# A change to a kernel

A Trainium2 kernel in Tile for eight cores. Each change is traced through the code before it is run; then its result is given, and at the end why.

## The inputs

From the reference program:

~~~python
D_MODEL = 1024
BATCH = 1
SEQ = 512
DEPTH = 1
D_MIX = D_MODEL
ATT_WIDTH = D_MIX // 2
HGRN_WIDTH = D_MIX - ATT_WIDTH
ATT_HEADS = 4
ATT_VDIM = ATT_WIDTH // ATT_HEADS
ATT_QKDIM = ATT_VDIM // 2
HGRN_HEADS = 4
HGRN_VDIM = HGRN_WIDTH // HGRN_HEADS
HGRN_EXPAND = 128
HGRN_FDIM = HGRN_HEADS * HGRN_EXPAND
N_GROUPS = 4
EXPERTS_PER_GROUP = 8
TOP_K = 2
D_EXPERT = 512
ROPE_THETA = 10000.0
NORM_EPS = 1e-6
SUBLN_EPS = 1e-5
Q_BLOCK = 128
CHUNK = 64
IN_COLS = 3 * ATT_WIDTH + 3 * HGRN_FDIM + 2 * HGRN_WIDTH
kernel_name = 'hymba_diffattn_hgrn2_hmoe_encoder'
_drawn_inputs = setup_float32
def setup_float32(seed: int = 0) -> dict:
    key = jax.random.key(0)
    ks = jax.random.split(key, 20)
    f32 = jnp.float32
    nrm = lambda k, shp, s: jax.random.normal(k, shp, f32) * s
    L, D, G, E, F = DEPTH, D_MODEL, N_GROUPS, EXPERTS_PER_GROUP, D_EXPERT
    return {
        'x': nrm(ks[0], (BATCH, SEQ, D), 1.0),
        'w_in': nrm(ks[1], (L, D, IN_COLS), D ** -0.5),
        'w_out': nrm(ks[2], (L, D_MIX, D), D_MIX ** -0.5),
        'g_mix': 1.0 + nrm(ks[3], (L, D), 0.02),
        'lam_params': nrm(ks[4], (L, 4, ATT_QKDIM), 0.1),
        'subln_g': 1.0 + nrm(ks[5], (L, ATT_VDIM), 0.02),
        'hgrn_gnorm_g': 1.0 + nrm(ks[6], (L, HGRN_VDIM), 0.02),
        'hgrn_lb': nrm(ks[7], (2, L + 1, HGRN_FDIM), 0.1),
        'g_ffn': 1.0 + nrm(ks[8], (L, D), 0.02),
        'w_gr': nrm(ks[9], (L, D, G), D ** -0.5),
        'b_gr': nrm(ks[10], (L, G), 0.01),
        'w_er': nrm(ks[11], (L, G, D, E), D ** -0.5),
        'b_er': nrm(ks[12], (L, G, E), 0.01),
        'w_gate': nrm(ks[13], (L, G, E, D, F), D ** -0.5),
        'w_up': nrm(ks[14], (L, G, E, D, F), D ** -0.5),
        'w_down': nrm(ks[15], (L, G, E, F, D), F ** -0.5),
        'g_final': 1.0 + nrm(ks[16], (D,), 0.02),
    }
def setup_float32(seed=0):
    import zlib
    import numpy as np
    out = dict(_drawn_inputs(seed))
    spreads = {}
    factors = {'lam_params': 91.472,
     'subln_g': 8.564,
     'hgrn_gnorm_g': 12.247,
     'hgrn_lb': 6.718,
     'b_gr': 24.059,
     'b_er': 19.931,
     'g_final': 23.401,
     'g_ffn': 5.352}
    for name, (base, spread) in spreads.items():
        noise = np.random.default_rng([zlib.crc32(name.encode()), seed]).standard_normal(out[name].shape)
        drawn = base * np.exp(spread * noise) if base else spread * noise
        out[name] = __import__('jax').numpy.asarray(drawn.astype(out[name].dtype))
    for name, factor in factors.items():
        out[name] = (out[name] * factor).astype(out[name].dtype)
    return out
def setup_inputs():
    return {k: jnp.asarray(v).astype(jnp.bfloat16) for k, v in setup_float32(0).items()}
~~~

## The kernel

This version passes the check below. Parts that the changes do not touch are left out, as marked.

~~~python
import numpy as np
import ml_dtypes
import concourse.bass as bass
from concourse import mybir
F32 = mybir.dt.float32
BF = mybir.dt.bfloat16
I32 = mybir.dt.int32
OP = mybir.AluOpType
AF = mybir.ActivationFunctionType
AX = mybir.AxisListType
ALL = [list(range(8))]
LAMBDA_INIT = 0.8 - 0.6
def input_shard_spec():
    ax = ("core_a", "core_b", "hbm")
    return {
        "w_gate": (None, None, ax, None, None),
        "w_up": (None, None, ax, None, None),
        "w_down": (None, None, ax, None, None),
    }
def host_tables():
    T, half = 512, 32
    eye = np.eye(128, dtype=np.float32)
    flip = eye[::-1].copy()
    ji = np.stack([eye, flip])
    perm = np.zeros((128, 128), np.float32)
# ... lines 26 to 30 left out
    ang = (np.arange(T, dtype=np.float32)[:, None] * inv[None, :]).astype(np.float32).astype(np.float64)
    rows = np.arange(128) % 32
    cos = np.cos(ang).T[rows].astype(np.float32)
    sin = np.sin(ang).T[rows].astype(np.float32)
    cs = np.stack([cos, sin], axis=1)
    cs = np.stack([cs, cs[:, :, ::-1]])
# ... lines 37 to 39 left out
    m16 = np.tile(m16, (1, 4))
    tri = (s < t).astype(np.float32)
    slot = 1024 * (np.arange(256) // 64) + np.arange(256) % 64 + 1.0
    slot2 = np.arange(128) % 64 + 1.0
    x7 = np.concatenate([np.arange(7), 64.0 * (np.arange(7) + 1)])
    slots = np.tile(np.concatenate([slot, slot2, x7]).astype(np.float32), (128, 1))
# ... lines 46 to 61 left out
    pair = np.tile(np.eye(64, dtype=np.float32), (2, 2))
    pair16 = np.tile(np.eye(16, dtype=np.float32), (8, 4))
# ... lines 64 to 66 left out
    bfc = np.concatenate([tri, cone, eye, sel.reshape(128, 64), cid, own.reshape(128, 256)], axis=1).astype(ml_dtypes.bfloat16)
    return dict(
        place=place.reshape(8, 128, 256).astype(ml_dtypes.bfloat16),
        ji16=ji.astype(ml_dtypes.bfloat16), ji32=np.concatenate([ji, fl], axis=2), cs=np.ascontiguousarray(cs),
        pair=np.concatenate([pair, pair16, slots], axis=1), f32c=np.concatenate([eye, perm], axis=1), m16=m16, bfc=bfc,
    )
def kernel(tc, ins, outs):
    nc = tc.nc
    out = outs[0]
    tabs = host_tables()
    D = {k: nc.inline_tensor(np.ascontiguousarray(v), name="tab_" + k) for k, v in tabs.items()}
    x = ins["x"][0]
    w_in = ins["w_in"][0]
    w_out = ins["w_out"][0]
    pid = nc.partition_id()
    head = pid // 2
    dr = pid % 2
    with (
        tc.tile_pool(name="wts", bufs=1) as wp,
        tc.tile_pool(name="keep", bufs=1) as kp,
        tc.tile_pool(name="ps", bufs=8, space=bass.MemoryType.PSUM) as pp,
    ):
        fp = tc.tile_pool(name="front", bufs=1)
        fpc = fp
        fp = fp.__enter__()
        xt = fp.tile([128, 4, 1024], BF, name="xt", tag="xt", bufs=1)
        win = fp.tile([128, 8, 640], BF, name="win")
        def bank(dt=F32):
            n = 512 if dt == F32 else 1024
            return pp.tile([128, n], dt, tag="b", name="bank")
        ji16 = kp.tile([128, 128], BF, name="ji16")
        ji32 = kp.tile([128, 130], F32, name="ji32")
        gmix = kp.tile([128, 8], BF, name="gmix")
        gmixf = kp.tile([128, 8], F32, name="gmixf")
        load = nc.sync.dma_start
        load(out=gmix[:], in_=ins["g_mix"][0].rearrange("(k p) -> p k", p=128))
        f32c = kp.tile([128, 256], F32, name="f32c")
        load(out=f32c[:], in_=D["f32c"][:, :])
        identf, perm = f32c[:, 0:128], f32c[:, 128:256]
        bfc = kp.tile([128, 720], BF, name="bfc")
        load(out=bfc[:], in_=D["bfc"][:, :])
        tri, identb = bfc[:, 0:128], bfc[:, 256:384]
        cone, cid = bfc[0:2, 128:256], bfc[0:2, 448:464]
        sel = bfc[:, 384:448].rearrange("p (o f) -> p o f", o=2)
        own = bfc[:, 464:720].rearrange("p (i o f) -> p i o f", i=2, o=2)
        for i in range(4):
            row = dr * (3 - 2 * i) + i
            load(out=xt[:, i, :], in_=x[bass.ds(row * 128, 128), :])
            if i == 0:
                load(out=ji16[:], in_=D["ji16"][bass.ds(dr, 1)].rearrange("o p f -> (o p) f"))
        wv = w_in.rearrange("(k p) c -> p k c", p=128)
        HF, HQ, QK, VH = 0, 128, 256, 384
        load(out=win[:, :, HF:HF + 128], in_=wv[:, :, bass.ds(dr * 512 + head * 128 + 2048, 128)])
        load(out=win[:, :, HQ:HQ + 128], in_=wv[:, :, bass.ds(head * 128 + 1536, 128)])
        load(out=ji32[:], in_=D["ji32"][bass.ds(dr, 1)].rearrange("o p f -> (o p) f"))
        load(out=win[:, :, QK:QK + 64], in_=wv[:, :, bass.ds(head * 128 + dr * 64, 64)])
        load(out=win[:, :, QK + 64:QK + 128], in_=wv[:, :, bass.ds(head * 128 + dr * 64 + 512, 64)])
        pairt = kp.tile([128, 590], F32, name="pairt")
        load(out=pairt[:], in_=D["pair"][:, :])
        lbt = kp.tile([128, 2], BF, name="lbt")
        lbv = ins["hgrn_lb"][:].rearrange("d l c -> c d l")
        load(out=lbt[:], in_=lbv[bass.ds(head * 128, 128), bass.ds(dr, 1), :].rearrange("c o l -> c (o l)"))
        load(out=win[:, :, VH:VH + 128], in_=wv[:, :, bass.ds(head * 128 + 1024, 128)])
        load(out=win[:, :, VH + 128:VH + 256], in_=wv[:, :, bass.ds(head * 128 + 3072, 128)])
        cs = fp.tile([128, 2, 512], F32, name="cs")
        load(out=cs[:], in_=D["cs"][bass.ds(dr, 1)].rearrange("o p a f -> (o p) a f"))
        xo2 = kp.tile([128, 512], BF, name="xo2")
        xov = x.rearrange("(i s j) (h f) -> h s i j f", i=4, s=8, h=2)
        for h in range(2):
            load(out=xo2[64 * h:64 * h + 32, :], in_=xov[h, bass.ds(pid, 1), 0:2].rearrange("s i j f -> (s i) j f"))
            load(out=xo2[64 * h + 32:64 * h + 64, :], in_=xov[h, bass.ds(7 - pid, 1), 2:4].rearrange("s i j f -> (s i) j f"))
        small = kp.tile([128, 1 + 1 + 8], BF, name="small")
        load(out=small[:, 0:1], in_=ins["subln_g"][0].rearrange("(p o) -> p o", o=1))
        load(out=small[:, 1:2], in_=ins["hgrn_gnorm_g"][0].rearrange("(p o) -> p o", o=1))
        load(out=small[:, 2:10], in_=ins["g_ffn"][0].rearrange("(k p) -> p k", p=128))
        wr = kp.tile([128, 8, 36], BF, name="wr")
# ... lines 143 to 145 left out
        wrow = fp.tile([128, 1024], BF, name="wrow")
        load(out=wrow[:], in_=w_out[bass.ds(pid * 128, 128), :])
        m16 = fp.tile([128, 512], mybir.dt.uint8, name="m16")
        load(out=m16[:], in_=D["m16"][:, :])
        whg = wp.tile([128, 8, 512], BF, name="whg", tag="whg", bufs=1)
        load(out=whg[:], in_=wv[:, :, 3584:4096])
        br = kp.tile([64, 36], BF, name="br")
        load(out=br[:, 0:4], in_=ins["b_gr"][0:1, :].to_broadcast([64, 4]))
        load(out=br[:, 4:36], in_=ins["b_er"][0:1].rearrange("o g e -> o (g e)").to_broadcast([64, 32]))
        lamp = kp.tile([128, 4, 64], BF, name="lamp")
        load(out=lamp[:], in_=ins["lam_params"][0:1].to_broadcast([128, 4, 64]))
        gfin = kp.tile([64, 256], BF, name="gfin")
        gffb = kp.tile([128, 512], BF, name="gffb")
# ... lines 159 to 163 left out
        wo = wp.tile([128, 8, 1024], BF, name="wo", tag="wo", bufs=1)
        load(out=wo[:], in_=w_out.rearrange("(k p) c -> p k c", p=128))
        wg = wp.tile([128, 4, 8, 512], BF, name="wg")
        wu = wp.tile([128, 4, 8, 512], BF, name="wu")
        def load_gu(w, name, g):
            load(out=w[:, g], in_=ins[name][0, g, 0].rearrange("(k p) f -> p k f", p=128))
# ... lines 170 to 173 left out
        def after(a, b):
            tc.add_manual_dep(a.ins, b.ins.name, mybir.DependencyInfo(mybir.DependencyClass.NoSync, mybir.DependencyReason.DATA), reason="order")
        class InOrder:
            def __init__(self, eng):
                self.eng, self.last = eng, None
            def __getattr__(self, name):
                def call(*a, **k):
                    r = getattr(self.eng, name)(*a, **k)
                    if self.last is not None:
                        after(r, self.last)
                    self.last = r
                    return r
                return call
        class E:
            pe, act, dve, pool = (InOrder(e) for e in (nc.tensor, nc.scalar, nc.vector, nc.gpsimd))
            def fresh():
                for e in (E.pe, E.act, E.dve, E.pool):
                    e.last = None
        LNEXP = "natural_log_exp_and_others"
        nc.scalar.preload_act_table_set(LNEXP)
        eps = kp.tile([128, 1], F32, name="eps")
        E.pool.memset(eps[:], 1e-6)
        eps6 = eps[:, 0:1]
        hot = kp.tile([128, 512], BF, name="hot")
        E.pool.memset(hot[:], 0.0)
        onef = kp.tile([128, 128], F32, name="onef")
        E.pool.memset(onef[:], 1.0)
        oneb = kp.tile([128, 128], BF, name="oneb")
        E.pool.memset(oneb[:], 1.0)
        def warm(n):
            ps = bank()
            for _ in range(n):
                E.pe.matmul(ps[:], hot[:, 0:128], hot[:], start=True, stop=True)
        snd = kp.tile([128, 8, 128], F32, name="snd")
        rcv = kp.tile([128, 8, 128], F32, name="rcv")
        plc = kp.tile([128, 2, 128], BF, name="plc")
        load(out=plc[:].rearrange("p i t -> p (i t)"), in_=D["place"][bass.ds(pid, 1)].rearrange("o p f -> (o p) f"))
        h2 = kp.tile([128, 512], BF, name="h2")
        smf = kp.tile([128, 10], F32, name="smf")
        pair, pair16 = pairt[:, 0:128], pairt[0:64, 128:192]
        slot, slot2, x7 = pairt[:, 192:448], pairt[:, 448:576], pairt[:, 576:590]
        w2a = kp.tile([128, 8, 36], F32, name="w2a")
        def rsqrt(dst, src):
            E.act.activation(dst, src, AF.Ln, bias=eps[0:src.shape[0], 0:1])
            E.act.activation(dst, dst, AF.Exp, scale=-0.5)
        def sigmoid(dst, src, act=None):
            act = act or E.act
            act.activation(dst, src, AF.Exp, scale=-1.0)
            act.activation(dst, dst, AF.Ln, bias=1.0)
            act.activation(dst, dst, AF.Exp, scale=-1.0)
        def ft(name, w=512, dt=F32, tag=None):
            if tag:
                return fp.tile([128, w], dt, name=name, tag=tag, bufs=1)
            return fp.tile([128, w], dt, name=name)
        E.dve.tensor_copy(gmixf[:], gmix[:])
        ssq = fp.tile([128, 4], F32, name="ssq")
# ... lines 230 to 235 left out
        xh = fp.tile([128, 8, 512], BF, name="xh", tag="big", bufs=2)
        xl = fp.tile([128, 8, 512], BF, name="xl", tag="big", bufs=2)
        rcol = fp.tile([128, 4], F32, name="rcol")
        dg = ft("dg", tag="sc")
        warm(7)
        pf, pq = bank(), bank()
        def mm_in(ps, c0, k, j):
            E.pe.matmul(ps[:], win[:, k, c0:c0 + 128], (xh, xl)[j][:, k, :], start=(k == 0 and j == 0), stop=(k == 7 and j == 1))
        tps = {}
        def x_t(k):
            ps, o = (tps[k - 6][0], 512) if k >= 6 else (bank(BF), 0)
            tps[k] = (ps, o)
            for i in range(4):
                E.pe.transpose(ps[:, o + i * 128:o + (i + 1) * 128], xt[:, i, k * 128:(k + 1) * 128], ji16[:])
# ... lines 250 to 258 left out
        rps = bank()
        E.pe.matmul(rps[:, 0:4], ji32[:, 0:128], ssq[:], start=True, stop=True)
        rsqrt(rcol[:], rps[:, 0:4])
        for i in range(4):
# ... lines 263 to 266 left out
        for k in range(8):
            if k == 5:
                E.pe.matmul(rbp[:], onef[:], dg[:], start=True, stop=True)
            mm_in(pf, HF, k, 1)
        for k in range(8):
            mm_in(pq, HQ, k, 1)
        rb = ft("rb", tag="rb")
        lbf = fp.tile([128, 4], F32, name="lbf")
# ... lines 275 to 280 left out
        lb, oml, noml = lbf[:, 1:2], lbf[:, 2:3], lbf[:, 3:4]
        E.act.copy(rb[:], rbp[:])
        pqk = bank()
        for k in range(8):
            for j in range(2):
                mm_in(pqk, QK, k, j)
        vi = fp.tile([128, 4, 256], F32, name="vi")
        pvi = {}
        def proj_vi(i):
            ps = pvi[i] = bank()
            for k in range(8):
                for j, src in enumerate((xh, xl)):
                    E.pe.matmul(ps[:, 0:256], src[:, k, i * 128:(i + 1) * 128], win[:, k, VH:VH + 256], start=(k == 0 and j == 0), stop=(k == 7 and j == 1))
        def evac_vi(i):
            E.act.activation(vi[:, i, :], pvi[i][:, 0:256], AF.Identity, scale=rcol[:, i:i + 1])
# ... lines 296 to 312 left out
        nb = fp.tile([128, 4], F32, name="nb")
        E.dve.tensor_scalar(nb[:], b[:, 127:512:128], -1.0, None, OP.mult)
        w01 = [fp.tile([128, 512], F32, name=f"w01{i}", tag="dl", bufs=2) for i in range(2)]
# ... lines 316 to 324 left out
        def lview(t, h):
            return t[:].rearrange("p (n s) -> p n s", s=2 * h)
        def delta(lv):
            h = 256 >> lv
            n = 256 // h
            bv = lview(b, h)
            dls[lv] = dl = fp.tile([128, 512], F32, name=f"dl{lv}", tag="dl", bufs=2)
            dv = lview(dl, h)
            ref = bv[:, :, h - 1:h].to_broadcast([128, n, h])
            E.pool.tensor_tensor(dv[:, :, 0:h], ref, bv[:, :, 0:h], OP.subtract)
            E.pool.tensor_tensor(dv[:, :, h:2 * h], bv[:, :, h:2 * h], ref, OP.subtract)
        def xw_k(lv, w):
            xws.append(fp.tile([128, 512], F32, name=f"xw{lv}"))
            h = 256 >> lv
            E.dve.tensor_tensor(lview(xws[lv], h)[:, :, 0:h], lview(w, h)[:, :, 0:h], lview(kk, h)[:, :, 0:h], OP.mult)
        def xw_q(lv, w):
            h = 256 >> lv
            E.dve.tensor_tensor(lview(xws[lv], h)[:, :, h:2 * h], lview(w, h)[:, :, h:2 * h], lview(qq, h)[:, :, h:2 * h], OP.mult)
# ... lines 343 to 346 left out
        pr = bank()
        E.pe.matmul(pr[:], perm, qk[:], start=True, stop=True)
        dd = ft("dd")
        b16 = b[:].rearrange("p (n s) -> p n s", s=16)
# ... lines 351 to 360 left out
        kl = fp.tile([64, 512], BF, name="kl")
        evac_vi(0)
        E.act.copy(sa[0:64, :], qk[0:64, :])
        E.act.copy(sb[64:128, :], qk[64:128, :])
        E.act.copy(sb[0:64, :], qk[64:128, :])
        E.dve.tensor_tensor(sa[64:128, :], qk[0:64, :], sa[0:64, :], OP.subtract)
        E.dve.tensor_tensor(kl[:], qk[64:128, :], sb[64:128, :], OP.subtract)
# ... lines 368 to 370 left out
        xoT = kp.tile([128, 8, 64], BF, name="xoT")
# ... lines 372 to 375 left out
        pex = fp.tile([128, 4, 512], F32, name="pex", tag="xt", bufs=1)
        pn = fp.tile([128, 2, 4, 512], BF, name="pn", tag="big", bufs=2)
        mx = fp.tile([128, 12], F32, name="mx")
        psc = {}
        def score(i):
            ps = psc[i] = bank()
            E.pe.matmul(ps[:], sa[:, i * 128:(i + 1) * 128], sb[:], start=True, stop=False)
            E.pe.matmul(ps[:], sa[0:64, i * 128:(i + 1) * 128], kl[:], start=False, stop=True)
            E.dve.tensor_reduce(mx[:, i:i + 1], ps[:], AX.X, OP.max)
            E.dve.tensor_scalar(mx[:, i:i + 1], mx[:, i:i + 1], -0.125, None, OP.mult)
        def softmax(i):
            E.act.activation(pex[:, i, :], psc[i][:], AF.Exp, bias=mx[:, i:i + 1], scale=0.125, accum_out=mx[:, 4 + i:5 + i])
        def diag(i):
            E.dve.reciprocal(mx[:, 8 + i:9 + i], mx[:, 4 + i:5 + i])
        def p_hi(i):
            E.act.activation(pn[:, 0, i, :], pex[:, i, :], AF.Identity, scale=mx[:, 8 + i:9 + i])
        def p_lo(i):
            E.dve.scalar_tensor_tensor(pn[:, 1, i, :], pex[:, i, :], mx[:, 8 + i:9 + i], pn[:, 0, i, :], OP.mult, OP.subtract)
# ... lines 394 to 419 left out
        pl = bank()
        E.pe.matmul(pl[:], hot[:, 0:128], hot[:], start=True, stop=True)
        softmax(2)
        softmax(3)
        xw_k(4, dls[4])
        xw_q(4, dls[4])
        a0 = fp.tile([128, 2, 256], F32, name="a0", tag="z", bufs=1)
        a1 = fp.tile([128, 2, 128], F32, name="a1")
        ad = fp.tile([128, 4, 128], F32, name="ad", tag="zq", bufs=1)
        pa0 = bank()
        for s in range(2):
            E.pe.matmul(pa0[:, s * 256:(s + 1) * 256], xws[0][:, s * 128:(s + 1) * 128], xws[0][:, 256:512], start=True, stop=True)
        pa1 = bank()
        for n in range(2):
            E.pe.matmul(pa1[:, n * 128:(n + 1) * 128], xws[1][:, 256 * n:256 * n + 128], xws[1][:, 256 * n + 128:256 * n + 256], start=True, stop=True)
        pd = bank()
        for i in range(4):
            E.pe.matmul(pd[:, i * 128:(i + 1) * 128], dk[:, i * 128:(i + 1) * 128], dq[:, i * 128:(i + 1) * 128], start=True, stop=True)
        for lv in (2, 3, 4):
            h = 256 >> lv
            for n in range(512 // (2 * h)):
                t0 = 2 * h * n
                so_ = t0 % 128
                E.pe.matmul(pl[so_:so_ + h, t0 + h:t0 + 2 * h], xws[lv][:, t0:t0 + h], xws[lv][:, t0 + h:t0 + 2 * h], start=True, stop=True, skip_group_check=True)
        p_hi(0)
        p_lo(0)
        p_hi(1)
        p_lo(1)
        evac_vi(3)
        E.act.copy(a0[:].rearrange("p a f -> p (a f)"), pa0[:])
        E.act.copy(a1[:].rearrange("p a f -> p (a f)"), pa1[:, 0:256])
        diag(2)
        diag(3)
# ... lines 453 to 460 left out
        vhl = fp.tile([128, 2, 4, 128], BF, name="vhl", tag="ff", bufs=1)
# ... lines 462 to 464 left out
        gwf = kp.tile([128, 8, 36], F32, name="gwf")
        gwr = kp.tile([128, 8, 2, 36], BF, name="gwr")
# ... lines 467 to 469 left out
        wrt = fp.tile([128, 8, 128], BF, name="wrt", tag="rb", bufs=1)
        pwr = bank(BF)
        for k in range(8):
            E.pe.transpose(pwr[:, k * 128:(k + 1) * 128], wrow[:, k * 128:(k + 1) * 128], identb)
        E.act.copy(wrt[:].rearrange("p k t -> p (k t)"), pwr[:])
        xoh = kp.tile([128, 2, 8, 64], BF, name="xoh")
        xog = ft("xog", tag="sc")
# ... lines 477 to 480 left out
        so = kp.tile([128, 2], F32, name="so")
        jo = ft("jo", 512, BF, tag="u1")
        E.act.activation(jo[:], xo2[:], AF.Square, scale=1.0 / 32, accum_out=so[:, 0:1])
        lpf = kp.tile([128, 2, 64], F32, name="lpf")
        lam = kp.tile([128, 4], F32, name="lam")
# ... lines 486 to 490 left out
        gsub = kp.tile([128, 1], F32, name="gsub")
        E.dve.tensor_scalar(gsub[:], smf[:, 0:1], (1.0 - LAMBDA_INIT) * 0.1 ** 0.5, None, OP.mult)
        po = bank()
        for i in range(4):
            mm = [(vi[:, i, 128:256], ad[:, i, :])]
            if i % 2 == 1:
                mm.append((vi[:, i - 1, 128:256], a1[:, i // 2, :]))
            if i >= 2:
                for s in range(2):
                    mm.append((vi[:, s, 128:256], a0[:, s, (i - 2) * 128:(i - 1) * 128]))
            for j, (l, r) in enumerate(mm):
                E.pe.matmul(po[:, i * 128:(i + 1) * 128], l, r, start=(j == 0), stop=(j == len(mm) - 1))
        def ship(kind, first, second):
            v = snd[:].rearrange("p S (k i j) -> p k i S j", k=2, i=4)[:, kind]
            for i in range(2):
                E.act.copy(v[:, i], first.rearrange("p (i S j) -> p i S j", i=2, S=8)[:, i])
            for i in range(2):
                E.dve.tensor_copy(v[:, 2 + i], second.rearrange("p (i S j) -> p i S j", i=2, S=8)[:, i, ::-1])
        ship(1, po[:, 0:256], po[:, 256:512])
        pT = fp.tile([128, 4, 2, 512], BF, name="pT", tag="big", bufs=2)
        def p_t(j):
            ps = bank(BF)
            for a in range(2):
                for i in range(4):
                    E.pe.transpose(ps[:, a * 512 + i * 128:a * 512 + (i + 1) * 128], pn[:, a, i, j * 128:(j + 1) * 128], identb)
            (E.act.copy if j % 2 else E.dve.tensor_copy)(pT[:, j].rearrange("p a t -> p (a t)"), ps[:])
        p_t(0)
        p_t(1)
# ... lines 519 to 521 left out
        w2s = kp.tile([128, 36], F32, name="w2s")
        E.dve.tensor_copy(w2s[:], pw2[:, 0:36])
        E.dve.tensor_tensor(w2s[:], w2s[:], pw2[:, 36:72], OP.add)
        with tc.collective(replica_groups=ALL, shared_outs=[w2a[:]], sems=1) as cc:
            (rs,) = cc.sems
            inc = cc.remote_dma_broadcast_einops(w2a[:], w2s[:], remote_sem=rs, repeat="R p f -> S p R f")
            cc.wait_inc(rs, inc, acquire=[w2a[:]])
        po1 = bank()
        E.pe.matmul(po1[:, 0:1], pair, so[:, 0:1], start=True, stop=True)
        rsqrt(so[:, 1:2], po1[:, 0:1])
        dgo = kp.tile([64, 64], F32, name="dgo")
# ... lines 533 to 535 left out
        ps = bank()
        E.pe.matmul(ps[:, 0:64], onef[0:64, :], dgo[:], start=True, stop=True)
        ro = kp.tile([128, 64], F32, name="ro")
        E.act.copy(ro[:], ps[:, 0:64])
        pah = [bank(), bank()]
        for hf_ in range(2):
            for j in range(4):
                for a, c in ((0, 0), (1, 0), (0, 1)):
                    E.pe.matmul(pah[hf_][:, 0:256], vhl[:, a, j], pT[:, j, c, 256 * hf_:256 * hf_ + 256], start=(j == 0 and a + c == 0), stop=(j == 3 and c == 1))
        ship(0, *(p[:, 0:256] for p in pah))
        with tc.collective(replica_groups=ALL, shared_outs=[rcv[:]], sems=1) as cc:
            (rs,) = cc.sems
            inc = cc.remote_dma_broadcast_einops(rcv[:], snd[:], remote_sem=rs, rearrange="R p S f -> S p R f")
            cc.wait_inc(rs, inc, acquire=[rcv[:]])
        ps = bank()
# ... lines 551 to 554 left out
        zg = kp.tile([128, 4, 64], F32, name="zg")
        gate = kp.tile([128, 4, 64], F32, name="gate")
        E.dve.tensor_tensor(zg[:], ps[:, 0:256].rearrange("p (m t) -> p m t", m=4), ro[:].unsqueeze(1).to_broadcast([128, 4, 64]), OP.mult)
        E.act.activation(gate[:], zg[:], AF.Exp, scale=-1.0)
        lx = kp.tile([64, 36], F32, name="lx")
        ps = bank()
# ... lines 561 to 565 left out
        late = tc.tile_pool(name="late", bufs=1, reuse_waits="tile")
        lp = late.__enter__()
        wd = lp.tile([128, 4, 4, 1024], BF, name="wd")
        hn_all = lp.tile([128, 4, 1024], BF, name="hn_all")
        cb_all = lp.tile([128, 4, 32], F32, name="cb_all")
        mk_all = lp.tile([128, 4, 32], BF, name="mk_all")
        def load_wd(g, src):
            nc.gpsimd.tensor_copy(wd[0:1, g, 0, 0:2], src)
            load(out=wd[:, g], in_=ins["w_down"][0, g, 0].rearrange("(k p) f -> p k f", p=128))
        tok = tc.tile_pool(name="tok", bufs=1)
        tp_ = tok.__enter__()
        rv = rcv[:].rearrange("p (h c) (k t) -> p h c k t", c=2, k=2)
        ob = tp_.tile([128, 2, 4, 64], F32, name="ob")
        E.dve.scalar_tensor_tensor(ob[:, 0], rv[:, :, 1, 0, ::-1], lam[:, 2:3], rv[:, :, 0, 0, :], OP.mult, OP.add)
        nc.gpsimd.tensor_tensor(ob[:, 1], rv[:, :, 0, 1, :], rv[:, :, 1, 1, ::-1], OP.add)
        def load_late(w, g, src, ks=slice(0, 8)):
            nc.gpsimd.tensor_copy(w[0:1, g, ks.start, 0:2], src)
            load(out=w[:, g, ks], in_=ins["w_gate" if w is wg else "w_up"][0, g, 0].rearrange("(k p) f -> p k f", p=128)[:, ks])
        for w, g in ((wu, 2), (wg, 3)):
            load_late(w, g, rcv[0:1, 0, 0:2])
        if True:
            osq = tp_.tile([128, 2, 256], F32, name="osq")
            cat = tp_.tile([128, 8, 64], F32, name="cat")
            cath = tp_.tile([128, 8, 64], BF, name="cath")
# ... lines 590 to 595 left out
            nc.gpsimd.tensor_tensor(ob[:, 1], ob[:, 1], gate[:], OP.mult)
            warm(4)
            ph = bank()
            E.pe.matmul(ph[:], identb, xo2[:], start=True, stop=False, skip_group_check=True)
            ron = tp_.tile([128, 2, 256], F32, name="ron")
            pon = [bank(), bank()]
            for a in range(2):
                E.pe.matmul(pon[a][:, 0:256], onef[:], osq[:, a], start=True, stop=True)
                rsqrt(ron[:, a], pon[a][:, 0:256])
            gcols = (gsub[:], smf[:, 1:2])
            for dst in (cath, cat):
                for a in range(2):
                    E.dve.scalar_tensor_tensor(dst[:, 4 * a:4 * a + 4].rearrange("p h t -> p (h t)"), obf[:, a], gcols[a], ron[:, a, :], OP.mult, OP.mult)
            warm(4)
            for c in range(8):
                for hf_ in range(2):
                    E.pe.matmul(ph[64 * hf_:64 * hf_ + 64, :], cath[:, c, :], wo[:, c, hf_ * 512:(hf_ + 1) * 512], start=False, stop=(c == 7), skip_group_check=True)
            pl2 = bank()
            for c in range(8):
                E.pe.matmul(pl2[0:64, 0:36], cat[:, c, :], w2a[:, c, :], start=(c == 0), stop=(c == 7))
            st = tp_.tile([128, 2], F32, name="st")
            jh = tp_.tile([128, 512], BF, name="jh")
            E.act.activation(jh[:], ph[:], AF.Square, scale=1.0 / 32, accum_out=st[:, 0:1])
            hg_ = tp_.tile([128, 512], F32, name="hg_")
            E.dve.tensor_tensor(hg_[:], ph[:], gffb[:], OP.mult)
            lraw = tp_.tile([64, 36], F32, name="lraw")
            E.dve.tensor_tensor(lraw[:], pl2[0:64, 0:36], lx[:], OP.add)
            pc = bank()
            E.pe.matmul(pc[:, 0:1], pair, st[:, 0:1], start=True, stop=True)
            rhc = st[:, 1:2]
            rsqrt(rhc, pc[:, 0:1])
            lg = tp_.tile([64, 36], F32, name="lg")
            E.dve.scalar_tensor_tensor(lg[:], lraw[:], st[0:64, 1:2], br[:], OP.mult, OP.add)
            hnt = lp.tile([128, 512], BF, name="hnt")
            E.act.activation(hnt[:], hg_[:], AF.Identity, scale=rhc)
            warm(14)
            gm, gs, ngm, dn, rw = (tp_.tile([64, 1], F32, name=n) for n in ("gm", "gs", "ngm", "dn", "rw"))
            E.dve.tensor_reduce(gm[:], lg[:, 0:4], AX.X, OP.max)
            out4 = tp_.tile([64, 4], F32, name="out4")
            E.dve.tensor_scalar(out4[:], lg[:, 0:4], gm[:], -1e30, OP.is_lt, OP.mult)
            E.dve.tensor_scalar(ngm[:], gm[:], -1.0, None, OP.mult)
            es = tp_.tile([64, 32], F32, name="es")
            E.dve.tensor_tensor(es[:].rearrange("p (g e) -> p g e", g=4), lg[:, 4:36].rearrange("p (g e) -> p g e", g=4), out4[:].unsqueeze(2).to_broadcast([64, 4, 8]), OP.add)
            ge = tp_.tile([64, 4], F32, name="ge")
            E.act.activation(ge[:], lg[:, 0:4], AF.Exp, bias=ngm[:], accum_out=gs[:])
            t8 = tp_.tile([64, 8], F32, name="t8")
            E.dve.max(t8[:], es[:])
            mk = lp.tile([64, 32], BF, name="mk")
            E.dve.tensor_scalar(mk[:], es[:], t8[:, 1:2], None, OP.is_ge)
            ex = tp_.tile([64, 1], F32, name="ex")
            E.act.activation(ex[:], t8[:, 0:1], AF.Exp, bias=t8[:, 1:2], scale=-1.0)
            o2 = tp_.tile([64, 32], F32, name="o2")
            cb = lp.tile([64, 32], F32, name="cb")
            E.dve.tensor_scalar(dn[:], ex[:], 1.0, gs[:], OP.add, OP.mult)
            E.dve.tensor_scalar(o2[:], es[:], t8[:, 1:2], ex[:], OP.is_equal, OP.mult)
            E.dve.reciprocal(rw[:], dn[:])
            E.dve.scalar_tensor_tensor(o2[:], es[:], t8[:, 0:1], o2[:], OP.is_equal, OP.add)
            E.dve.tensor_scalar(cb[:], o2[:], rw[:], None, OP.mult)
            E.dve.tensor_copy(h2[:], ph[:])
            E.act.preload_act_table_set("silu_and_others")
            E.fresh()
            HNP = "R (i j) f -> S (R j) i f"
            with tc.collective(replica_groups=ALL, shared_outs=[hn_all[:], cb_all[:], mk_all[:]], sems=5) as cc:
                def send(sem, dst, src):
                    return (sem, cc.remote_dma_broadcast_einops(dst, src, remote_sem=sem, repeat=HNP, sizes=dict(i=4)), dst)
                s = cc.sems
                sent = [
                    send(s[0], hn_all[:, :, 0:256], hnt[0:64, 0:256]),
                    send(s[1], mk_all[:], mk[:]),
                    send(s[2], hn_all[:, :, 256:512], hnt[0:64, 256:512]),
                    send(s[3], hn_all[:, :, 512:1024], hnt[64:128, :]),
                    send(s[4], cb_all[:], cb[:]),
                ]
                for sem, inc, dst in sent:
                    cc.wait_inc(sem, inc, acquire=[dst])
            load_late(wu, 3, hn_all[0:1, 0, 512:514])
            for g in range(4):
                load_wd(g, hn_all[0:1, 0, 512:514])
        tok.__exit__(None, None, None)
        with tc.tile_pool(name="moe", bufs=1) as mp, tc.tile_pool(name="moe2", bufs=2) as mp2:
            nm = E.dve
            def mine(t):
                return t[:].rearrange("p i (g e) -> p i g e", g=4)[:, :, :, bass.ds(pid, 1)].rearrange("p i g o -> p i (g o)")
            msk = mp.tile([128, 4, 4], BF, name="msk")
            nm.tensor_copy(msk[:], mine(mk_all))
            pps = bank()
            E.pe.matmul(pps[:, 0:16], cone, cid, start=True, stop=False, skip_group_check=True)
            for i in range(4):
                o = pps[:, 4 * i:4 * i + 4]
                for s in range(i + 1):
                    E.pe.matmul(o, oneb[:] if s < i else tri, msk[:, s, :], start=False, stop=(s == i), skip_group_check=True)
            for i in range(4):
                E.pe.matmul(pps[:, 16:20], oneb[:], msk[:, i, :], start=(i == 0), stop=(i == 3), skip_group_check=True)
            warm(2)
            k4 = mp.tile([128, 4, 4], F32, name="k4")
            key = mp.tile([128, 4], F32, name="key")
            nm.tensor_tensor(k4[:], pps[:, 0:16].rearrange("p (i g) -> p i g", i=4), msk[:], OP.mult)
            nm.tensor_reduce(key[:], k4[:], AX.X, OP.add)
            P = mp.tile([128, 4, 256], BF, name="P")
            for i in range(4):
                nm.tensor_scalar(P[:, i, :], slot, key[:, i:i + 1], None, OP.is_equal)
            x28 = mp.tile([128, 4, 7], F32, name="x28")
            ext = mp.tile([128, 4], F32, name="ext")
            cum = mp.tile([128, 4], F32, name="cum")
            l28 = mp.tile([128, 7, 4], F32, name="l28")
            eb = mp.tile([128, 7], F32, name="eb")
            sx = mp.tile([128, 7], F32, name="sx")
            ids = mp.tile([128, 7], F32, name="ids")
            ei = mp.tile([128, 9], I32, name="ei")
            b7, t7 = x7[:, 0:7], x7[:, 7:14]
            nm.tensor_tensor(x28[:], pps[:, 16:20].unsqueeze(2).to_broadcast([128, 4, 7]), t7.unsqueeze(1).to_broadcast([128, 4, 7]), OP.is_gt)
# ... lines 707 to 715 left out
            nm.tensor_copy(ei[:, 7:8], cum[:, 3:4])
            ke = mp.tile([128, 4], F32, name="ke")
            PE_ = mp.tile([128, 4, 128], BF, name="PE_")
            nm.tensor_scalar(ke[:], key[:], ids[:, 0:1], None, OP.subtract)
            for i in range(4):
                nm.tensor_scalar(PE_[:, i, :], slot2, ke[:, i:i + 1], None, OP.is_equal)
            web = mp.tile([128, 4], BF, name="web")
            wsum = mp.tile([128, 4], F32, name="wsum")
            nm.tensor_reduce(wsum[:], mine(cb_all), AX.X, OP.add)
            nm.tensor_copy(web[:], wsum[:])
            wx = wp.tile([128, 2, 8, 512], BF, name="wx", tag="wo", bufs=1)
            wdx = wp.tile([128, 4, 1024], BF, name="wdx", tag="whg", bufs=1)
            e0 = nc.vector.value_load(ei[0:1, 0:1], min_val=0, max_val=3)
            for u, w in enumerate((wg, wu)):
                E.dve.tensor_copy(wx[:, u].rearrange("p k f -> p (k f)"), w[:, bass.ds(e0, 1)].rearrange("p o k f -> p (o k f)"))
            yp = mp.tile([128, 4, 1024], BF, name="yp")
            xg = mp.tile([128, 8, 320], BF, name="xg")
            for k in range(8):
                ps = bank()
                for i in range(4):
                    E.pe.matmul(ps[:, 0:256], hn_all[:, i, k * 128:(k + 1) * 128], P[:, i], start=(i == 0), stop=(i == 3))
                E.act.copy(xg[:, k, 0:256], ps[:, 0:256])
            def put_pt(dst, src, eng=E.dve):
                eng.tensor_copy(dst[:, 0:256], src[:, 0:256])
                eng.tensor_copy(dst[:, 256:512].rearrange("p (i r j) -> p i r j", i=2, r=8), src[:, 256:512].rearrange("p (i r j) -> p i r j", i=2, r=8)[:, :, ::-1])
            hid = mp.tile([128, 5, 4, 64], BF, name="hid")
            silu_last = []
            def gate_up(j, w_g, w_u):
                pg = bank()
                for u, w in enumerate((w_g, w_u)):
                    for f in range(4):
                        for k in range(8):
                            E.pe.matmul(pg[:, u * 256 + f * 64:u * 256 + f * 64 + 64], w(k, f), xg[:, k, 64 * j:64 * j + 64], start=(k == 0), stop=(k == 7))
                sl = mp2.tile([128, 256], F32, name="sl")
                silu_last.append(E.act.activation(sl[:], pg[:, 0:256], AF.Silu))
                E.dve.tensor_tensor(hid[:, j].rearrange("p f s -> p (f s)"), sl[:], pg[:, 256:512], OP.mult)
            def static(w, g):
                return lambda k, f: w[:, g, k, f * 128:(f + 1) * 128]
            gate_up(0, static(wg, 0), static(wu, 0))
            pwx = bank(BF)
            for i in range(4):
                E.pe.transpose(pwx[:, i * 128:(i + 1) * 128], PE_[:, i], identb)
            PT = mp.tile([128, 3, 512], BF, name="PT")
            put_pt(PT[:, 2], pwx[:, 0:512])
            pse = bank()
            for k in range(8):
                for i in range(4):
                    E.pe.matmul(pse[:, k * 64:(k + 1) * 64], hn_all[:, i, k * 128:(k + 1) * 128], PE_[:, i, 0:64], start=(i == 0), stop=(i == 3))
            E.act.copy(xg[:, :, 256:320], pse[:].rearrange("p (k s) -> p k s", k=8))
            gate_up(1, static(wg, 1), static(wu, 1))
            pall = bank()
            for i in range(4):
                E.pe.matmul(pall[:, 0:32], oneb[:], mk_all[:, i], start=(i == 0), stop=(i == 3))
            xall = mp.tile([128, 8, 4, 7], F32, name="xall")
            ea = mp.tile([128, 9], F32, name="ea")
# ... lines 771 to 778 left out
            wsl = mp.tile([128, 3], F32, name="wsl")
# ... lines 780 to 786 left out
            ys = mp.tile([128, 2, 1024], BF, name="ys")
            yse = mp.tile([128, 512], BF, name="yse")
            def down(q):
                for hf_ in range(2):
                    py = bank()
                    for f in range(4):
                        for e in range(2):
                            E.pe.matmul(py[64 * e:64 * e + 64, :], hid[:, 2 * q + e, f], wd[:, 2 * q + e, f, hf_ * 512:(hf_ + 1) * 512], start=(f == 0), stop=(f == 3), skip_group_check=True)
                    if hf_:
                        E.act.activation(ys[:, q, 512:1024], py[:], AF.Identity, scale=wsl[:, q:q + 1])
                    else:
                        E.dve.tensor_scalar(ys[:, q, 0:512], py[:], wsl[:, q:q + 1], None, OP.mult)
            gate_up(4, *(lambda k, f, u=u: wx[:, u, k, f * 128:(f + 1) * 128] for u in range(2)))
            gate_up(2, static(wg, 2), static(wu, 2))
            down(0)
            E.dve.tensor_copy(wdx[:].rearrange("p k f -> p (k f)"), wd[:, bass.ds(e0, 1)].rearrange("p o k f -> p (o k f)"))
            gate_up(3, static(wg, 3), static(wu, 3))
            def dyn(w, e):
                return lambda k, f: w[:, bass.ds(e, 1), k, f * 128:(f + 1) * 128].rearrange("p o f -> p (o f)")
            pye = bank()
            for f in range(4):
                for hf_ in range(2):
                    E.pe.matmul(pye[64 * hf_:64 * hf_ + 64, :], hid[:, 4, f], wdx[:, f, hf_ * 512:(hf_ + 1) * 512], start=(f == 0), stop=(f == 3), skip_group_check=True)
            E.dve.tensor_scalar(yse[:], pye[:], wsl[:, 2:3], None, OP.mult)
            down(1)
            E.act.preload_act_table_set(LNEXP)
            yrr = wp.tile([128, 2, 4, 1024], BF, name="yrr", tag="wo", bufs=1)
            yr, yrf = yrr[:, 0], yrr[:, 1]
            pss = {}
            def further(i):
                pss[i] = [bank(), bank()]
                if i >= 2:
                    for hf_ in range(2):
                        rows = slice(64 * hf_, 64 * hf_ + 64)
                        E.pe.matmul(pss[i][hf_][:], plc[rows, i - 2, :], h2[rows, :], start=True, stop=False, skip_group_check=True)
                for hf_ in range(2):
                    rows = slice(64 * hf_, 64 * hf_ + 64)
                    E.pe.matmul(pss[i][hf_][:], PT[rows, 2, i * 128:(i + 1) * 128], yse[rows, :], start=(i < 2), stop=False, skip_group_check=True)
            oa = wp.tile([128, 4, 1024], BF, name="oa", tag="whg", bufs=1)
            sqs = mp.tile([64, 8], F32, name="sqs")
            jk = mp.tile([64, 256], BF, name="jk")
            of = [mp.tile([64, 256], BF, name=f"of{i}") for i in range(4)]
            def scatter(i):
                for hf_ in range(2):
                    for q in range(2):
                        E.pe.matmul(pss[i][hf_][:], PT[:, q, i * 128:(i + 1) * 128], ys[:, q, hf_ * 512:(hf_ + 1) * 512], start=False, stop=(q == 1), skip_group_check=True)
                    (E.act.copy if hf_ else E.dve.tensor_copy)(yp[:, i, 512 * hf_:512 * hf_ + 512], pss[i][hf_][:])
            def exchange(cc, i, dst, src):
                inc = cc.remote_dma_broadcast_einops(dst[:, i:i + 1], src[:, i:i + 1], remote_sem=cc.sems[i], rearrange="R (S a) i f -> S (R a) i f")
                cc.wait_inc(cc.sems[i], inc, acquire=[dst[:, i:i + 1]])
            fps = {}
            def total(i):
                ps = fps[i] = bank()
                for o in range(2 if i < 2 else 0):
                    E.pe.matmul(ps[0:64, 0:256], own[:, i, o], h2[:, 256 * o:256 * o + 256], start=(o == 0), stop=False, skip_group_check=True)
                for c in (0, 2, 1, 3):
                    E.pe.matmul(ps[32 * (c // 2):32 * (c // 2) + 32, 0:256], sel[:, c % 2], yr[:, i, 256 * c:256 * c + 256], start=(i >= 2 and c % 2 == 0), stop=(c % 2 == 1), skip_group_check=True)
                E.act.activation(jk[:], ps[0:64, 0:256], AF.Square, scale=1.0 / 32, accum_out=sqs[:, 2 * i:2 * i + 1])
            def norm(i):
                c = sqs[:, 2 * i:2 * i + 2]
                pc = bank()
                E.pe.matmul(pc[0:64, 0:1], pair16, c[:, 0:1], start=True, stop=True)
                rsqrt(c[:, 1:2], pc[0:64, 0:1])
                E.dve.scalar_tensor_tensor(of[i][:], fps[i][0:64, 0:256], c[:, 1:2], gfin[:], OP.mult, OP.mult)
            def send(cc, i, oa):
                sem = cc.sems[4 + i]
                inc = cc.remote_dma_broadcast_einops(oa[:, i].rearrange("p (c f) -> p c f", c=4), of[i][:].rearrange_multi_partition("(c t) f -> c t f", c=4), remote_sem=sem, repeat="R c t f -> S (R t) c f")
                cc.wait_inc(sem, inc, acquire=[oa[:, i:i + 1]])
            PIECES = ((0, 1), (1, 2), (2, 3), (3, 4))
            def store(oa):
                for a, b_ in PIECES:
                    nc.sync.dma_start(out=out[0, 128 * a:128 * b_].rearrange("(i p) f -> p i f", p=128), in_=oa[:, a:b_])
            E.fresh()
            with tc.collective(replica_groups=ALL, shared_outs=[yr, oa[:]], sems=8) as cc:
                further(0)
                further(1)
                for i in range(4):
                    scatter(i)
                    exchange(cc, i, yr, yp)
                    if i < 2:
                        further(i + 2)
                    if i == 2:
                        total(0)
                norm(0)
                send(cc, 0, oa)
                total(1)
                total(2)
                norm(1)
                norm(2)
                send(cc, 1, oa)
                send(cc, 2, oa)
                total(3)
                norm(3)
                send(cc, 3, oa)
            store(oa)
            nmax = nc.values_load(ei[0:1, 8:9], min_val=0, max_val=7)
            with tc.If(nmax > 1), tc.tile_pool(name="more", bufs=1) as fb:
                ypf = yp
                nc.gpsimd.memset(ypf[:].rearrange("p i f -> p (i f)"), 0.0)
                nblk = nc.values_load(ei[0:1, 7:8], min_val=0, max_val=7)
                with tc.For_i(1, nblk) as bi:
                    eb_ = nc.tensor.value_load(ei[0:1, bass.ds(bi, 1)], min_val=0, max_val=3)
                    kf = fb.tile([128, 4], F32, name="kf")
                    Pf = fb.tile([128, 4, 128], BF, name="Pf")
                    nc.vector.tensor_tensor(kf[:], key[:], ids[:, bass.ds(bi, 1)].to_broadcast([128, 4]), OP.subtract)
                    for i in range(4):
                        nc.vector.tensor_scalar(Pf[:, i, :], slot2, kf[:, i:i + 1], None, OP.is_equal)
                    pf_ = bank()
                    for k in range(8):
                        for i in range(4):
                            nc.tensor.matmul(pf_[:, k * 64:(k + 1) * 64], hn_all[:, i, k * 128:(k + 1) * 128], Pf[:, i, 0:64], start=(i == 0), stop=(i == 3))
                    xf = fb.tile([128, 8, 64], BF, name="xf")
                    nc.vector.tensor_copy(xf[:].rearrange("p k s -> p (k s)"), pf_[:])
# ... lines 900 to 904 left out
                    sf = fb.tile([128, 256], F32, name="sf")
                    sigmoid(sf[:], pg[:, 0:256], nc.scalar)
                    nc.vector.tensor_tensor(sf[:], sf[:], pg[:, 0:256], OP.mult)
                    hf = fb.tile([128, 4, 64], BF, name="hf")
# ... lines 909 to 912 left out
                    Tf = fb.tile([128, 512], BF, name="Tf")
# ... lines 914 to 917 left out
                    wf = fb.tile([128, 1], F32, name="wf")
                    nc.vector.tensor_copy(wf[:], pw[:, 0:1])
                    yf_ = ys[0:64, 0]
                    for hh in range(2):
                        py = bank()
                        for f in range(4):
                            nc.tensor.matmul(py[0:64, :], hf[:, f], wd[:, bass.ds(eb_, 1), f, hh * 512:(hh + 1) * 512].rearrange("p o f -> p (o f)"), start=(f == 0), stop=(f == 3))
                        nc.vector.tensor_scalar(yf_[:, hh * 512:(hh + 1) * 512], py[0:64, :], wf[0:64], None, OP.mult)
                    for i in range(4):
                        for hh in range(2):
                            ps = bank()
                            nc.tensor.matmul(ps[:], Tf[0:64, i * 128:(i + 1) * 128], yf_[:, hh * 512:(hh + 1) * 512], start=True, stop=True)
                            yv = ypf[:, i, hh * 512:(hh + 1) * 512]
                            nc.vector.tensor_tensor(yv, ps[:], yv, OP.add)
                oa2 = fb.tile([128, 4, 1024], BF, name="oa2")
                E.fresh()
                with tc.collective(replica_groups=ALL, shared_outs=[yrf, oa2[:]], sems=8) as cc:
                    for i in range(4):
                        exchange(cc, i, yrf, yp)
# ... lines 937 to 944 left out
~~~

## The check

Each version is built for the chip and then run in the instruction-level simulator with its race detector on. The run must end, and the outputs must be finite and agree with the reference within bounds. A version can fail by a data race, a semaphore race, a deadlock, NaN or inf, wrong values, a read of memory that it has not written, or a refusal by the build. The simulator fills memory that was never written with NaN and refuses most reads of bytes that still belong to an earlier tile. Tile gives a tile its slot at its first write; tiles of one tag take their slots in the order in which the code first writes them, while other ready work may be reordered; a deadlock over slots is found when the kernel is built.

## Change 1, to the kernel above

~~~diff
--- before.py
+++ after.py
@@ -84,16 +84,18 @@
     with (
         tc.tile_pool(name="wts", bufs=1) as wp,
         tc.tile_pool(name="keep", bufs=1) as kp,
-        tc.tile_pool(name="ps", bufs=8, space=bass.MemoryType.PSUM) as pp,
+        tc.tile_pool(name="ps", bufs=4, space=bass.MemoryType.PSUM) as pp,
     ):
         fp = tc.tile_pool(name="front", bufs=1)
         fpc = fp
         fp = fp.__enter__()
         xt = fp.tile([128, 4, 1024], BF, name="xt", tag="xt", bufs=1)
         win = fp.tile([128, 8, 640], BF, name="win")
+        tags = ["b", "c"]
         def bank(dt=F32):
             n = 512 if dt == F32 else 1024
-            return pp.tile([128, n], dt, tag="b", name="bank")
+            tags.append(tags.pop(0))
+            return pp.tile([128, n], dt, tag=tags[-1], name="bank")
         ji16 = kp.tile([128, 128], BF, name="ji16")
         ji32 = kp.tile([128, 130], F32, name="ji32")
         gmix = kp.tile([128, 8], BF, name="gmix")
@@ -651,8 +653,8 @@
             E.dve.reciprocal(rw[:], dn[:])
             E.dve.scalar_tensor_tensor(o2[:], es[:], t8[:, 0:1], o2[:], OP.is_equal, OP.add)
             E.dve.tensor_scalar(cb[:], o2[:], rw[:], None, OP.mult)
-            E.dve.tensor_copy(h2[:], ph[:])
             E.act.preload_act_table_set("silu_and_others")
+            E.act.copy(h2[:], ph[:])
             E.fresh()
             HNP = "R (i j) f -> S (R j) i f"
             with tc.collective(replica_groups=ALL, shared_outs=[hn_all[:], cb_all[:], mk_all[:]], sems=5) as cc:
@@ -686,7 +688,13 @@
                     E.pe.matmul(o, oneb[:] if s < i else tri, msk[:, s, :], start=False, stop=(s == i), skip_group_check=True)
             for i in range(4):
                 E.pe.matmul(pps[:, 16:20], oneb[:], msk[:, i, :], start=(i == 0), stop=(i == 3), skip_group_check=True)
-            warm(2)
+            tags[:] = ["c"]
+            pss = {2: [bank(), bank()], 3: [bank(), bank()]}
+            tags[:] = ["b"]
+            for i in (2, 3):
+                for hf_ in range(2):
+                    rows = slice(64 * hf_, 64 * hf_ + 64)
+                    E.pe.matmul(pss[i][hf_][:], plc[rows, i - 2, :], h2[rows, :], start=True, stop=False, skip_group_check=True)
             k4 = mp.tile([128, 4, 4], F32, name="k4")
             key = mp.tile([128, 4], F32, name="key")
             nm.tensor_tensor(k4[:], pps[:, 0:16].rearrange("p (i g) -> p i g", i=4), msk[:], OP.mult)
@@ -730,11 +738,13 @@
                 E.dve.tensor_copy(wx[:, u].rearrange("p k f -> p (k f)"), w[:, bass.ds(e0, 1)].rearrange("p o k f -> p (o k f)"))
             yp = mp.tile([128, 4, 1024], BF, name="yp")
             xg = mp.tile([128, 8, 320], BF, name="xg")
-            for k in range(8):
-                ps = bank()
+            for k0, nk in ((0, 2), (2, 1), (3, 1), (4, 1), (5, 1), (6, 1), (7, 1)):
+                pks = [bank() for k in range(nk)]
                 for i in range(4):
-                    E.pe.matmul(ps[:, 0:256], hn_all[:, i, k * 128:(k + 1) * 128], P[:, i], start=(i == 0), stop=(i == 3))
-                E.act.copy(xg[:, k, 0:256], ps[:, 0:256])
+                    for k in range(nk):
+                        E.pe.matmul(pks[k][:, 0:256], hn_all[:, i, (k0 + k) * 128:(k0 + k + 1) * 128], P[:, i], start=(i == 0), stop=(i == 3))
+                for k in range(nk):
+                    E.act.copy(xg[:, k0 + k, 0:256], pks[k][:, 0:256])
             def put_pt(dst, src, eng=E.dve):
                 eng.tensor_copy(dst[:, 0:256], src[:, 0:256])
                 eng.tensor_copy(dst[:, 256:512].rearrange("p (i r j) -> p i r j", i=2, r=8), src[:, 256:512].rearrange("p (i r j) -> p i r j", i=2, r=8)[:, :, ::-1])
@@ -812,13 +822,9 @@
             E.act.preload_act_table_set(LNEXP)
             yrr = wp.tile([128, 2, 4, 1024], BF, name="yrr", tag="wo", bufs=1)
             yr, yrf = yrr[:, 0], yrr[:, 1]
-            pss = {}
             def further(i):
-                pss[i] = [bank(), bank()]
-                if i >= 2:
-                    for hf_ in range(2):
-                        rows = slice(64 * hf_, 64 * hf_ + 64)
-                        E.pe.matmul(pss[i][hf_][:], plc[rows, i - 2, :], h2[rows, :], start=True, stop=False, skip_group_check=True)
+                if i < 2:
+                    pss[i] = [bank(), bank()]
                 for hf_ in range(2):
                     rows = slice(64 * hf_, 64 * hf_ + 64)
                     E.pe.matmul(pss[i][hf_][:], PT[rows, 2, i * 128:(i + 1) * 128], yse[rows, :], start=(i < 2), stop=False, skip_group_check=True)
@@ -867,6 +873,7 @@
                         further(i + 2)
                     if i == 2:
                         total(0)
+                tags[:] = ["b", "c"]
                 norm(0)
                 send(cc, 0, oa)
                 total(1)
~~~

### Trace

1. Hunks in the diff's order.
 - Pool `ps`: `bufs=8` becomes `bufs=4`. `bank()` now rotates a Python list `tags`, so tiles carry tag "b" or "c".
 - `h2` copy from `ph`: moves from `E.dve` to `E.act`, after the silu table preload.
 - After the `pps` matmuls: `warm(2)` goes. Four tag "c" banks are made as `pss[2]` and `pss[3]`, and the `plc` x `h2` matmuls are issued there. `tags` then becomes `["b"]`.
 - `xg` gather: the first two k share a group with i outside; k = 2 to 7 stay single.
 - `further`: the `plc` part and the empty `pss` dict go; banks are made for i < 2 only.
 - Before `norm(0)`: `tags` returns to `["b", "c"]`.

2. PSUM size. Two tags with four slots each make 8 tiles. An fp32 tile of 512 columns and a bf16 tile of 1024 columns are both 2048 bytes, one bank. The total is 8 x 2 KiB = 16 KiB per partition, exactly what the Trainium skill's PSUM page gives. Nothing else printed takes PSUM.

3. The rotation by hand. With `["b","c"]`, `tags.append(tags.pop(0))` gives `["c","b"]`, and `tags[-1]` is "b". The next call gives "c", then "b". With a list of one, the pop and append leave it unchanged, so every call returns that tag. `tags[:] =` mutates the same list, so the nested function sees it and needs no `nonlocal`.

4. Can the front starve one tag where eight common slots sufficed? The printed calls start with `warm(7)`, one tile, which PE alone releases. Then come `pf` and `pq`, one per tag if no hidden call intervenes, and six `x_t` banks (k = 0 to 5; k = 6, 7 reuse the banks of 0 and 1). Six alternating tiles are three per tag, so with `pf` and `pq` each tag holds four. That is full, not over. `rps` then needs a slot of its tag, and the transposed banks are emptied into `xh` and `xl` without needing `rps`. The copies are in partly unseen lines.

5. Later front tiles. `pl`, `pa0`, `pa1` and `pd` are consecutive calls, two per tag. `pvi[3]` may still be live, because `evac_vi(3)` stands after `p_lo(1)`. `psc[2]` and `psc[3]` are read by `softmax(2)` and `softmax(3)`, which stand before `evac_vi(3)` on ACT and need no later PE work. Of these tiles, one tag therefore holds at most two of the four plus `pvi[3]` once the scores drain. That is three of these, within four. Calls inside the omitted lines cannot be counted, so exact parity stays open here.

6. The router stretch. `ph` lives from its identity matmul until the `h2` copy. Meanwhile `pon` (two), `pl2`, `pc` and the warm tiles pass by. Each `pon` is read by `rsqrt`, `pl2` by `lraw`, and `pc` by `rsqrt(rhc, ...)`. Only `ph` stays, so neither tag reaches five.

7. The moved copy. Is ACT allowed to read `ph` and write bf16? ScalarE reads PSUM and writes SBUF, and `h2` is a `kp` tile. Is Copy present once `silu_and_others` is loaded? The Trainium skill's ScalarE page says cheap functions such as copy appear in every set, so the result is not a table miss. Readers of `h2` are the new matmuls and `total`, both later in the code, and Tile tracks the tile dependency. `InOrder` also keeps the copy behind the preload.

8. The four early banks. Before them `pps` has either tag; its parity hangs on unseen calls, so both are tried.
 - `pps` on "b": the four "c" slots hold older tiles only. The last of these (`pc`, `pl2`, `ph`, warm tiles) have readers that precede this point, so all four drain.
 - `pps` on "c": `pss[3][1]` waits until `pps` is released. Its printed readers are `k4` and `x28`, both on DVE. Do they depend on PE work behind that matmul? `k4` needs `pps` and `msk`, and `x28` needs `pps` and a table; `key` and `P` follow from DVE data and tables. None needs `pss`. DVE drains, the slot frees and PE goes on. An unseen later reader of `pps` cannot be ruled in or out from the text.

9. Are the new matmuls legal and initialised? `plc[rows, i-2, :]` is [64,128] and `h2[rows, :]` is [64,512], both bf16 and both starting at partition 0 or 64. The output is [128,512] fp32, one bank. `plc` was loaded from `D["place"]`, and `h2` was written in step 7. Row tiles 0 and 64 write different tiles, hence different banks, so the row-tile collision that the PSUM page warns of does not arise.

10. Do the open groups survive the MoE phase? All tiles made next carry "b", so no other start touches the four "c" banks before `scatter(3)`. M is 128 and N is 512, so the h2 matmul sets every bit. `further(2)` then uses `start=(i < 2)`, which is False, and adds; `scatter(2)` adds with `start=False`. The sum has the same three parts as before.

11. Gather groups by hand. Trip (0, 2): `pks` has two b banks; for i = 0 to 3 each takes hn_all columns 0:128 and 128:256, with start at i = 0 and stop at i = 3. Separate banks keep the interleaved groups independent. Trip (3, 1): columns 384:512. Trip (7, 1): columns 896:1024. The copies write `xg[:, k0 + k, 0:256]` for all k = 0 to 7 once. The bank count peaks at two plus draining predecessors.

12. MoE with four b slots. `gate_up` takes one `pg` read by Silu on ACT and the multiply on DVE. `pwx`, `pse` and `pall` follow; `pwx` and `pse` are emptied before the `gate_up(1)` elementwise work. `down` uses one `py` at a time, and `pye` is read by the `yse` line. Is some reader queued behind an operation that needs a fifth bank? For `down(0)`, the DVE and ACT reads need `wsl` and `py` only, with `wsl` made in omitted lines before it. `wdx` needs loaded `wd` and the released `whg` tile, not a new bank. None of the printed orders closes a loop.

13. End phase. `further(0)` and `further(1)` take all four b slots, which need `py` of `down(1)` released; its reads wait on nothing in `further`. `scatter(0)` copies out `pss[0]` and frees two. `further(2)`, `scatter(1)`, `further(3)` and `scatter(2)` need no new bank. `total(0)` is still under `["b"]` and takes a slot freed by `scatter(0)`. After the reset: `norm(0)` b, `total(1)` c, `total(2)` b, `norm(1)` c, `norm(2)` b, `total(3)` c, `norm(3)` b. By `total(1)` the c banks of `pss[2]` are already being copied out by `scatter(2)`, which comes earlier on both engines.

14. Names and removals. `pss` is bound at kernel level before `further` and `scatter` read it. `warm(2)` fed no reader and carried no wait that data relies on. Semaphore counts and `sems=` are untouched. In the `For_i` body `bank()` alternates from `["b","c"]` or its rotation, and the printed tiles there are read soon after they are made.

15. Weighing. No printed line yields a race, a stale read or a changed sum. The riskiest new access is the set of four c banks held open from the routing step to the scatters. `tags[:] = ["b"]` closes it, since every later tile before `norm(0)` stays out of tag "c". The residual risk is a slot cycle through an unseen `bank()` call in the front or an unseen late reader of `pps`. The forecast is a pass.

Verdict before the run: it passes the check (chance of passing: 80 in 100).

### Result

The version passed the check.

## Why change 1 passed

A near version deadlocked:

~~~text
concourse.bass_interp.DeadlockException: Deadlock detected!
Tile bank_1608 (needed by I-1610, InstMatmult from kernel.py::183) is waiting for a slot of tag 'c' of pool 'ps' (bufs=4); all of that tag's slots are held by bank_1011, bank_1012, bank_1013, bank_1014.
If the tiles on a line above must be live at the same time, raise bufs= for their tag or give some of them another tag.
Core 0, ins I-1613, InstMatmult from kernel.py::183 deadlocked waiting for instruction I-1610, InstMatmult from kernel.py::183 to start in instruction I-1613
Core 0, ins I-1614, InstMatmult from kernel.py::183 deadlocked waiting for instruction I-1610, InstMatmult from kernel.py::183 to start in instruction I-1614
[cut]
~~~

From that version to this one:

~~~diff
--- before.py
+++ after.py
@@ -842,5 +842,4 @@
                 cc.wait_inc(cc.sems[i], inc, acquire=[dst[:, i:i + 1]])
             fps = {}
-            tags[:] = ["b", "c"]
             def total(i):
                 ps = fps[i] = bank()
@@ -875,4 +874,5 @@
                     if i == 2:
                         total(0)
+                tags[:] = ["b", "c"]
                 norm(0)
                 send(cc, 0, oa)
~~~

Change 1 parks `pss[2]` and `pss[3]`, four banks, in all four slots of tag "c" from the routing step until the scatters. The easiest place to break is any other `bank()` call that draws "c" before those banks are copied out. `tags[:] = ["b"]` prevents that, because `further(0)` and `further(1)` then take b slots. In this version `tags[:] = ["b", "c"]` comes after the loop, when all four scatters have already been issued.

The near version reset the list before `def total(i)`, ahead of that loop. There `further(0)` would draw "b" and then "c". The message says `bank_1608`, needed by I-1610, waits for tag "c", all of whose slots are held by `bank_1011` to `bank_1014`. These are `pss[0][1]`, the first tile to draw "c" after the reset, and the four parked banks, which draw "c" in a row where the rotation elsewhere alternates.

They are freed only by the copies in `scatter(2)` and `scatter(3)`. Those copies need matmuls queued on `E.pe` after the blocked one, so neither side can move.

The deciding rule comes from the code and the message: a tag has four slots, and a tile waits until one is released. Here the first later c tile is `total(1)`. `scatter(2)` and `scatter(3)` come before it and need no new bank, so slots come free. How this version runs on a chip is not shown.

The trace in hindsight. The forecast was right. Step 13 decided it: b slots for `further(0)` and `further(1)`, then c first at `total(1)`, after the scatters. Its tag sequence recounts correctly.

Step 8 is false where it says "`pc`, `pl2`, `ph`, warm tiles) have readers": a warm tile is only written by matmuls and has no reader, so its slot is released by PE alone. It also lists `pc` among the "c" tiles: only `warm(14)` draws a bank between `pc` and `pps`, so with `pps` on "b" `pc` is on "b" too. The drain still holds. Step 1 puts `tags[:] = ["b"]` after the `plc` matmuls; the diff has it before them, which changes no tag.

Steps 4, 5, 8 and 12 leaned on left-out lines for further `bank()` calls, readers of `pps` or the making of `wsl`. The pass settles that no slot cycle arises there; which tag `pps` takes stays unshown.

To carry over. When long-lived PSUM tiles fill every slot of one tag, list each later allocation in code order and check that none draws that tag before the copies that release it are issued. Check in particular where a tag rotation is switched back on.
